# Interleaving the remaining layer-0 modulation projections with context attention at a finer grain

A Trainium2 kernel in raw Bass, reviewed for correctness before it was run.

## The reference

~~~python
import math
import jax
import jax.numpy as jnp
from jax import lax
import numpy as np
D_MODEL = 1024
BATCH = 1
SEQ = 256
DEPTH = 2
GRID_W = 64
CTX_LEN = 256
HEAD_DIM = 64
BLOCK = 128
WINDOW = 128
ROPE_THETA = 10000.0
EPS = 1e-6
NEG_INF = -1e30
N_MOD = 6
MIX_WIDTH = D_MODEL
GROUP_WIDTH = MIX_WIDTH // 4
N_OUT_HEADS = MIX_WIDTH // HEAD_DIM
DIFF_HEADS = GROUP_WIDTH // HEAD_DIM
DIFF_QK_DIM = HEAD_DIM // 2
WIN_HEADS = GROUP_WIDTH // HEAD_DIM
WIN_KV_HEADS = WIN_HEADS // 2
GLOB_HEADS = GROUP_WIDTH // HEAD_DIM
GLOB_KV_HEADS = GLOB_HEADS // 2
HY_CH = GROUP_WIDTH
HY_ORDER = 2
HY_SHORT = 3
HY_BANDS = 16
HY_EMB = 1 + 2 * HY_BANDS
HY_HIDDEN = 64
HY_TARGET = 1e-2
HY_FAST = 0.3
HY_SLOW = 1.5
W_DIFF = 3 * DIFF_HEADS * HEAD_DIM
W_WIN = (WIN_HEADS + 2 * WIN_KV_HEADS) * HEAD_DIM
W_GLOB = (GLOB_HEADS + 2 * GLOB_KV_HEADS) * HEAD_DIM
W_HY = (HY_ORDER + 1) * HY_CH
D_IN = W_DIFF + W_WIN + W_GLOB + W_HY
SPLITS = (W_DIFF, W_DIFF + W_WIN, W_DIFF + W_WIN + W_GLOB)
PEER_HEADS = 8
N_KEYS = 128
N_EXPERTS = N_KEYS * N_KEYS
PEER_TOPK = 16
PEER_DK = 256
PEER_CHUNK = 128
kernel_name = 'hybrid_flow_backbone_peer'
def rmsnorm(x, g):
    xf = x.astype(jnp.float32)
    y = xf * lax.rsqrt(jnp.mean(xf * xf, axis=-1, keepdims=True) + EPS)
    return (y * g).astype(x.dtype)
def modulate(h, shift, scale):
    return h * (1.0 + scale) + shift
def axial_rope(n_tok, dim):
    rows = n_tok // GRID_W
    row = jnp.repeat(jnp.arange(rows, dtype=jnp.float32), GRID_W)
    col = jnp.tile(jnp.arange(GRID_W, dtype=jnp.float32), rows)
    axis_dim = dim // 2
    inv_freq = ROPE_THETA ** (-jnp.arange(0, axis_dim, 2, dtype=jnp.float32) / axis_dim)
    ang = jnp.concatenate([row[:, None] * inv_freq, col[:, None] * inv_freq], axis=-1)
    return jnp.cos(ang), jnp.sin(ang)
def apply_rope(x, cos, sin):
    shape = (1, x.shape[1]) + (1,) * (x.ndim - 3) + (cos.shape[-1],)
    c, s = cos.reshape(shape), sin.reshape(shape)
    x1, x2 = jnp.split(x.astype(jnp.float32), 2, axis=-1)
    return jnp.concatenate([x1 * c - x2 * s, x1 * s + x2 * c], axis=-1).astype(x.dtype)
def sink_softmax(s, sink):
    sink = sink.astype(jnp.float32)
    m = jnp.maximum(jnp.max(s, axis=-1, keepdims=True), sink)
    e = jnp.exp(s - m)
    return e / (jnp.sum(e, axis=-1, keepdims=True) + jnp.exp(sink - m))
def dense_attention(qs, ks, coefs, v, sink=None):
    B_, Lq, H, d = qs[0].shape
    G = v.shape[2]
    R = H // G
    dv = v.shape[-1]
    nb = Lq // BLOCK
    scale = d ** -0.5
    qb = tuple(q.reshape(B_, nb, BLOCK, G, R, d).swapaxes(0, 1) for q in qs)
    sink_b = None if sink is None else sink.reshape(1, G, R, 1, 1)
    def one_block(qblk):
        acc = None
        for q_, k_, coef in zip(qblk, ks, coefs):
            s = jnp.einsum('bqgrd,bkgd->bgrqk', q_, k_, preferred_element_type=jnp.float32) * scale
            p = jax.nn.softmax(s, axis=-1) if sink_b is None else sink_softmax(s, sink_b)
            acc = coef * p if acc is None else acc + coef * p
        return jnp.einsum('bgrqk,bkgd->bqgrd', acc.astype(v.dtype), v)
    o = lax.map(one_block, qb)
    return o.swapaxes(0, 1).reshape(B_, Lq, H, dv)
def window_attention(q, k, v, kc, vc, sink):
    B_, L_, H, d = q.shape
    G = k.shape[2]
    R = H // G
    nb = L_ // BLOCK
    scale = d ** -0.5
    def band(t):
        tb = t.reshape(B_, nb, BLOCK, G, t.shape[-1])
        pad = jnp.zeros_like(tb[:, :1])
        prev = jnp.concatenate([pad, tb[:, :-1]], axis=1)
        nxt = jnp.concatenate([tb[:, 1:], pad], axis=1)
        return jnp.concatenate([prev, tb, nxt], axis=2)
    kb, vb = band(k), band(v)
    qb = q.reshape(B_, nb, BLOCK, G, R, d)
    s_loc = jnp.einsum('bnqgrd,bnkgd->bgrnqk', qb, kb, preferred_element_type=jnp.float32) * scale
    qi = jnp.arange(BLOCK)[:, None]
    kj = jnp.arange(3 * BLOCK)[None, :]
    kpos = (jnp.arange(nb)[:, None, None] - 1) * BLOCK + kj
    valid = (jnp.abs(kj - BLOCK - qi) <= WINDOW) & (kpos >= 0) & (kpos < L_)
    s_loc = jnp.where(valid, s_loc, NEG_INF)
    s_ctx = jnp.einsum('bnqgrd,bkgd->bgrnqk', qb, kc, preferred_element_type=jnp.float32) * scale
    p = sink_softmax(jnp.concatenate([s_ctx, s_loc], axis=-1), sink.reshape(1, G, R, 1, 1, 1))
    p = p.astype(v.dtype)
    n_ctx = kc.shape[1]
    o = (jnp.einsum('bgrnqk,bkgd->bnqgrd', p[..., :n_ctx], vc)
         + jnp.einsum('bgrnqk,bnkgd->bnqgrd', p[..., n_ctx:], vb))
    return o.reshape(B_, L_, H, d)
def gqa_heads(t, n_q, n_kv, g_qk):
    B_, L_, _ = t.shape
    q, k, v = jnp.split(t, [n_q * HEAD_DIM, (n_q + n_kv) * HEAD_DIM], axis=-1)
    q = rmsnorm(q.reshape(B_, L_, n_q, HEAD_DIM), g_qk[0])
    k = rmsnorm(k.reshape(B_, L_, n_kv, HEAD_DIM), g_qk[1])
    return q, k, v.reshape(B_, L_, n_kv, HEAD_DIM)
def diff_attention(p, pc, g_qk, lam_vec, lambda_init, rope, want_ctx):
    def heads(t):
        B_, L_, _ = t.shape
        q, k, v = jnp.split(t, 3, axis=-1)
        q = rmsnorm(q.reshape(B_, L_, DIFF_HEADS, 2, DIFF_QK_DIM), g_qk[0])
        k = rmsnorm(k.reshape(B_, L_, DIFF_HEADS, 2, DIFF_QK_DIM), g_qk[1])
        return q, k, v.reshape(B_, L_, DIFF_HEADS, HEAD_DIM)
    q, k, v = heads(p)
    qc, kc, vc = heads(pc)
    q, k = apply_rope(q, *rope), apply_rope(k, *rope)
    lam_vec = lam_vec.astype(jnp.float32)
    lam = jnp.exp(jnp.sum(lam_vec[0] * lam_vec[1])) - jnp.exp(jnp.sum(lam_vec[2] * lam_vec[3])) + lambda_init
    coefs = (1.0, -lam)
    kk = jnp.concatenate([kc, k], axis=1)
    vv = jnp.concatenate([vc, v], axis=1)
    o = dense_attention((q[..., 0, :], q[..., 1, :]), (kk[..., 0, :], kk[..., 1, :]), coefs, vv)
    if not want_ctx:
        return o, None
    oc = dense_attention((qc[..., 0, :], qc[..., 1, :]), (kc[..., 0, :], kc[..., 1, :]), coefs, vc)
    return o, oc
def short_conv(u, w, b):
    up = jnp.pad(u, ((0, 0), (1, 1), (0, 0)))
    return up[:, :-2] * w[0] + up[:, 1:-1] * w[1] + up[:, 2:] * w[2] + b
def hyena_filters(n_tok, w1, b1, w2, b2, w3, b3, freq):
    t = jnp.linspace(0.0, 1.0, n_tok, dtype=jnp.float32)[:, None]
    w = (2.0 * math.pi / n_tok) * jnp.arange(n_tok, dtype=jnp.float32)[:, None]
    f = jnp.linspace(1e-4, HY_BANDS - 1, HY_BANDS, dtype=jnp.float32)[None, :]
    feat = jnp.concatenate([t, jnp.cos(f * w), -jnp.sin(f * w)], axis=-1)
    hdn = jnp.sin(freq * (feat @ w1 + b1))
    hdn = jnp.sin(freq * (hdn @ w2 + b2))
    filt = (hdn @ w3 + b3).astype(jnp.float32).reshape(n_tok, HY_ORDER, 2, HY_CH)
    deltas = jnp.abs(jnp.linspace(math.log(HY_TARGET) / HY_SLOW, math.log(HY_TARGET) / HY_FAST, HY_CH,
                                  dtype=jnp.float32))
    filt = filt * jnp.exp(-t[:, :, None, None] * deltas)
    fwd, bwd = filt[:, :, 0], filt[:, :, 1]
    kfull = jnp.concatenate([fwd, jnp.zeros_like(fwd[:1]), bwd[1:][::-1]], axis=0)
    return kfull / jnp.sum(jnp.abs(kfull), axis=0, keepdims=True)
def long_conv(z, kf):
    n = z.shape[1]
    zf = jnp.fft.rfft(z.astype(jnp.float32), n=2 * n, axis=1)
    hf = jnp.fft.rfft(kf, n=2 * n, axis=0)
    return jnp.fft.irfft(zf * hf[None], n=2 * n, axis=1)[:, :n].astype(z.dtype)
def hyena(u, conv_w, conv_b, filter_params, bias):
    n = u.shape[1]
    u = short_conv(u, conv_w, conv_b)
    v, x1, x2 = jnp.split(u, 3, axis=-1)
    kfull = hyena_filters(n, *filter_params)
    z = x1 * (long_conv(v, kfull[:, 0]) + bias[0] * v)
    return x2 * (long_conv(z, kfull[:, 1]) + bias[1] * z)
def merge_heads(o, g, w_out, lambda_init):
    B_, L_, _ = o.shape
    oh = rmsnorm(o.reshape(B_, L_, N_OUT_HEADS, HEAD_DIM), g.reshape(N_OUT_HEADS, HEAD_DIM))
    head_scale = jnp.where(jnp.arange(N_OUT_HEADS) < DIFF_HEADS, 1.0 - lambda_init, 1.0)[:, None]
    return (oh * head_scale.astype(oh.dtype)).reshape(B_, L_, MIX_WIDTH) @ w_out
def flat_heads(o):
    return o.reshape(o.shape[0], o.shape[1], -1)
def token_mixing(h, hc, rope_half, rope_full, lambda_init, want_ctx, w_in, g_qk_diff, lambda_diff,
                 g_qk_win, sink_win, g_qk_glob, hy_conv_w, hy_conv_b, hy_filter_params, hy_bias,
                 g_mix_out, w_out):
    pa, pw, pg, ph = jnp.split(h @ w_in, SPLITS, axis=-1)
    pac, pwc, pgc, phc = jnp.split(hc @ w_in, SPLITS, axis=-1)
    oa, oac = diff_attention(pa, pac, g_qk_diff, lambda_diff, lambda_init, rope_half, want_ctx)
    qw, kw, vw = gqa_heads(pw, WIN_HEADS, WIN_KV_HEADS, g_qk_win)
    qwc, kwc, vwc = gqa_heads(pwc, WIN_HEADS, WIN_KV_HEADS, g_qk_win)
    qw, kw = apply_rope(qw, *rope_full), apply_rope(kw, *rope_full)
    ob = window_attention(qw, kw, vw, kwc, vwc, sink_win)
    qg, kg, vg = gqa_heads(pg, GLOB_HEADS, GLOB_KV_HEADS, g_qk_glob)
    qgc, kgc, vgc = gqa_heads(pgc, GLOB_HEADS, GLOB_KV_HEADS, g_qk_glob)
    qg, kg = apply_rope(qg, *rope_full), apply_rope(kg, *rope_full)
    og = dense_attention((qg,), (jnp.concatenate([kgc, kg], axis=1),), (1.0,),
                         jnp.concatenate([vgc, vg], axis=1))
    oh = hyena(ph, hy_conv_w, hy_conv_b, hy_filter_params, hy_bias)
    lat = merge_heads(jnp.concatenate([flat_heads(oa), flat_heads(ob), flat_heads(og), oh], axis=-1),
                      g_mix_out, w_out, lambda_init)
    if not want_ctx:
        return lat, None
    obc = dense_attention((qwc,), (kwc,), (1.0,), vwc, sink=sink_win)
    ogc = dense_attention((qgc,), (kgc,), (1.0,), vgc)
    ohc = hyena(phc, hy_conv_w, hy_conv_b, hy_filter_params, hy_bias)
    ctx_out = merge_heads(jnp.concatenate([flat_heads(oac), flat_heads(obc), flat_heads(ogc), ohc], axis=-1),
                          g_mix_out, w_out, lambda_init)
    return lat, ctx_out
def peer(h, wq, keys, u_tab, v_tab):
    B_, L_, D_ = h.shape
    T = B_ * L_
    xt = h.reshape(T, D_)
    q = (xt @ wq).reshape(T, PEER_HEADS, 2, PEER_DK // 2)
    s = jnp.einsum('thpd,hpkd->thpk', q, keys, preferred_element_type=jnp.float32)
    s_top, i_top = lax.top_k(s, PEER_TOPK)
    cand = (s_top[..., 0, :, None] + s_top[..., 1, None, :]).reshape(T, PEER_HEADS, PEER_TOPK * PEER_TOPK)
    cidx = (i_top[..., 0, :, None] * N_KEYS + i_top[..., 1, None, :]).reshape(T, PEER_HEADS, PEER_TOPK * PEER_TOPK)
    best, pos = lax.top_k(cand, PEER_TOPK)
    experts = jnp.take_along_axis(cidx, pos, axis=-1)
    gate = jax.nn.softmax(best, axis=-1).astype(h.dtype)
    nc = T // PEER_CHUNK
    def one_chunk(args):
        xch, ech, gch = args
        act = jax.nn.gelu(jnp.einsum('chkd,cd->chk', u_tab[ech], xch))
        return jnp.einsum('chk,chkd->cd', gch * act, v_tab[ech])
    out = lax.map(one_chunk, (xt.reshape(nc, PEER_CHUNK, D_),
                              experts.reshape(nc, PEER_CHUNK, PEER_HEADS, PEER_TOPK),
                              gate.reshape(nc, PEER_CHUNK, PEER_HEADS, PEER_TOPK)))
    return out.reshape(B_, L_, D_)
def setup_inputs(seed: int = 0) -> dict:
    key = jax.random.key(seed)
    ks = iter(jax.random.split(key, 40))
    def nrm(shape, s):
        return jax.random.normal(next(ks), shape, jnp.float32) * s
    def gain(shape):
        return 1.0 + nrm(shape, 0.02)
    Ld = DEPTH
    return {
        'x': nrm((BATCH, SEQ, D_MODEL), 1.0),
        'c': nrm((BATCH, D_MODEL), 1.0),
        'ctx': nrm((BATCH, CTX_LEN, D_MODEL), 1.0),
        'c_ctx': nrm((D_MODEL,), 1.0),
        'w_mod': nrm((Ld, D_MODEL, N_MOD * D_MODEL), 0.5 * D_MODEL ** -0.5),
        'b_mod': nrm((Ld, N_MOD * D_MODEL), 0.01),
        'g_norm_mix': gain((Ld, D_MODEL)),
        'w_in': nrm((Ld, D_MODEL, D_IN), D_MODEL ** -0.5),
        'g_qk_diff': gain((Ld, 2, DIFF_QK_DIM)),
        'lambda_diff': nrm((Ld, 4, DIFF_QK_DIM), 0.1),
        'g_qk_win': gain((Ld, 2, HEAD_DIM)),
        'sink_win': nrm((Ld, WIN_HEADS), 0.5),
        'g_qk_glob': gain((Ld, 2, HEAD_DIM)),
        'hy_conv_w': nrm((Ld, HY_SHORT, W_HY), 0.5),
        'hy_conv_b': nrm((Ld, W_HY), 0.02),
        'hy_w1': nrm((Ld, HY_EMB, HY_HIDDEN), HY_EMB ** -0.5),
        'hy_b1': nrm((Ld, HY_HIDDEN), 0.1),
        'hy_w2': nrm((Ld, HY_HIDDEN, HY_HIDDEN), HY_HIDDEN ** -0.5),
        'hy_b2': nrm((Ld, HY_HIDDEN), 0.1),
        'hy_w3': nrm((Ld, HY_HIDDEN, 2 * HY_ORDER * HY_CH), HY_HIDDEN ** -0.5),
        'hy_b3': nrm((Ld, 2 * HY_ORDER * HY_CH), 0.02),
        'hy_freq': 1.0 + nrm((Ld, HY_HIDDEN), 0.1),
        'hy_bias': nrm((Ld, HY_ORDER, HY_CH), 0.5),
        'g_mix_out': gain((Ld, MIX_WIDTH)),
        'w_out': nrm((Ld, MIX_WIDTH, D_MODEL), MIX_WIDTH ** -0.5),
        'g_norm_ffn': gain((Ld, D_MODEL)),
        'peer_wq': nrm((Ld, D_MODEL, PEER_HEADS * PEER_DK), D_MODEL ** -0.5),
        'peer_keys': nrm((Ld, PEER_HEADS, 2, N_KEYS, PEER_DK // 2), (PEER_DK // 2) ** -0.5),
        'peer_u': nrm((Ld, N_EXPERTS, D_MODEL), D_MODEL ** -0.5),
        'peer_v': nrm((Ld, N_EXPERTS, D_MODEL), PEER_HEADS ** -0.5),
    }
def reference(x, c, ctx, c_ctx, w_mod, b_mod, g_norm_mix, w_in, g_qk_diff, lambda_diff, g_qk_win,
              sink_win, g_qk_glob, hy_conv_w, hy_conv_b, hy_w1, hy_b1, hy_w2, hy_b2, hy_w3, hy_b3,
              hy_freq, hy_bias, g_mix_out, w_out, g_norm_ffn, peer_wq, peer_keys, peer_u, peer_v):
    n_tok = x.shape[1]
    rope_half = axial_rope(n_tok, DIFF_QK_DIM)
    rope_full = axial_rope(n_tok, HEAD_DIM)
    xc = ctx
    sc = jax.nn.silu(c)
    scc = jax.nn.silu(c_ctx)
    for i in range(DEPTH):
        want_ctx = i < DEPTH - 1
        lambda_init = 0.8 - 0.6 * math.exp(-0.3 * i)
        m = (sc @ w_mod[i] + b_mod[i])[:, None, :]
        mc = scc @ w_mod[i] + b_mod[i]
        sh1, s1, g1, sh2, s2, g2 = jnp.split(m, N_MOD, axis=-1)
        sh1c, s1c, g1c, sh2c, s2c, g2c = jnp.split(mc, N_MOD, axis=-1)
        h = modulate(rmsnorm(x, g_norm_mix[i]), sh1, s1)
        hc = modulate(rmsnorm(xc, g_norm_mix[i]), sh1c, s1c)
        filt = (hy_w1[i], hy_b1[i], hy_w2[i], hy_b2[i], hy_w3[i], hy_b3[i], hy_freq[i])
        o, oc = token_mixing(h, hc, rope_half, rope_full, lambda_init, want_ctx, w_in[i], g_qk_diff[i],
                             lambda_diff[i], g_qk_win[i], sink_win[i], g_qk_glob[i], hy_conv_w[i],
                             hy_conv_b[i], filt, hy_bias[i], g_mix_out[i], w_out[i])
        x = x + g1 * o
        h2 = modulate(rmsnorm(x, g_norm_ffn[i]), sh2, s2)
        x = x + g2 * peer(h2, peer_wq[i], peer_keys[i], peer_u[i], peer_v[i])
        if want_ctx:
            xc = xc + g1c * oc
            h2c = modulate(rmsnorm(xc, g_norm_ffn[i]), sh2c, s2c)
            xc = xc + g2c * peer(h2c, peer_wq[i], peer_keys[i], peer_u[i], peer_v[i])
    return x
_drawn_inputs = setup_inputs
def setup_inputs(seed=0):
    import zlib
    import numpy as np
    out = dict(_drawn_inputs(seed))
    spreads = {}
    factors = {'g_norm_mix': 4.752,
     'g_qk_diff': 8.0,
     'lambda_diff': 5.602,
     'g_qk_win': 8.0,
     'sink_win': 8.0,
     'g_qk_glob': 8.0,
     'hy_conv_b': 4.398,
     'hy_b3': 6.177,
     'hy_freq': 4.1,
     'g_mix_out': 5.162,
     'g_norm_ffn': 4.665}
    for name, (base, spread) in spreads.items():
        noise = np.random.default_rng([zlib.crc32(name.encode()), seed]).standard_normal(out[name].shape)
        drawn = base * np.exp(spread * noise) if base else spread * noise
        out[name] = jnp.asarray(drawn.astype(out[name].dtype))
    for name, factor in factors.items():
        out[name] = (out[name] * factor).astype(out[name].dtype)
    return out
~~~

## The kernel before

This version passed the check below.

Parts that the change does not touch are left out, as marked.

~~~python
import math
from contextlib import ExitStack
import concourse.bass as bass
import numpy as np
from concourse import mybir
F32 = mybir.dt.float32
U32 = mybir.dt.uint32
I32 = mybir.dt.int32
ALU = mybir.AluOpType
ACT = mybir.ActivationFunctionType
X = mybir.AxisListType.X
P = 128
D = 1024
KC = D // P
DEPTH = 2
SEQ = 256
TT = SEQ // P
HD = 64
EPS = 1e-6
CW = 256
N_MOD = 6
GRID_W = 64
BANDS = 16
CTX, LAT = 0, 1
DQ, WQ, GQ, DK, WGK, DV, WGV, HY0 = range(8)
N_IN = 10
QK_AT = {DQ: 0, DK: 256, WQ: 512, GQ: 768, WGK: 1024}
QK_W = 1280
HEADS = 8
N_KEYS = 128
N_EXPERTS = N_KEYS * N_KEYS
TOPK = 16
NE = HEADS * TOPK
STEP = 4
STEPS = NE // STEP
UR = VR = STEP
IXB = 4
C_BMOD, C_GMIX, C_GFFN, C_GOUT, C_CONVW, C_CONVB, C_HYB, N_COLS = 0, 48, 56, 64, 72, 90, 96, 100
R_GQK, R_SINK, R_LAM, N_ROWS = 0, QK_W, QK_W + 4, QK_W + 4 + 128
T_C32, T_S32, T_C64, T_S64, T_MASK, N_TAB = 0, 16, 32, 64, 96, 224
NFB = 5
SCR = 5120
BANKS = 5
MAGIC = 1.5 * 2.0 ** 23
GELU_C = 0.044715
GELU_S = math.sqrt(2.0 / math.pi)
class Signal:
    def __init__(self, sem, name, ledger, step=1):
        self.sem, self.step, self.n = sem, step, 0
        self.counts = ledger.setdefault(name, {})
    def mark(self, *event):
        self.n += self.step
        self.counts[event or (self.n,)] = self.n
        return self.sem, self.step
    def also(self, *event):
        self.counts[event] = self.n
    def at(self, *event):
        return self.sem, self.counts.get(event, 1)
    def knows(self, *event):
        return event in self.counts
MOD_STEPS = 12
def weight_order():
    order = []
    for l in range(DEPTH):
        early = 2 * mod_early(l)
        order += [("mod", l, j) for j in range(early)]
        for s in (CTX, LAT):
            full = s == LAT or l < DEPTH - 1
            order += [("in", l, j, s) for j in (range(N_IN) if full else (DK, WGK, DV, WGV))]
            if s == CTX:
                order += [("mod", l, j) for j in range(early, N_MOD * D // CW)]
            if full:
                order += [("out", l, j, s) for j in range(D // CW)]
                order += [("wq", l, j, s) for j in range(HEADS)]
    return order
def mod_early(l):
    return MOD_STEPS if l else 4
WS = 3
def product_of(kind, l, j, s=None):
    if kind == "mod":
        return ("mod", l, j // 2) if j % 2 else ("modhalf", l, j // 2)
    return {"in": "in", "out": "out", "wq": "pq"}[kind], l, s, j
def build(nc, dram, ledger):
    ctx = ExitStack()
    with ctx:
        def sb(name, shape, dt=F32):
            return ctx.enter_context(nc.sbuf_tensor(name, shape, dt))
        def signal(name, step=1):
            return Signal(ctx.enter_context(nc.semaphore(name)), name, ledger, step)
        xT = sb("xT", [P, KC, 2 * SEQ])
        hT = sb("hT", [P, KC, SEQ])
        ident = sb("ident", [P, P])
        ones = sb("ones", [P, P])
        zeros = sb("zeros", [P, P])
        half_ones = sb("half_ones", [P, P])
        norm_cols = sb("norm_cols", [P, 2])
        dft = sb("dft", [P, TT, 512])
        idft = sb("idft", [P, 4, SEQ])
        tab = sb("tab", [P, TT, N_TAB])
        cols = sb("cols", [P, DEPTH, N_COLS])
        rows = sb("rows", [P, N_ROWS])
        w_sb = sb("w_sb", [P, WS, KC, CW])
        cvec = sb("cvec", [P, 3, KC, 2])
        modT = sb("modT", [P, DEPTH, 48, 2])
        amix = sb("amix", [P, DEPTH, KC, 2])
        affn = sb("affn", [P, DEPTH, KC, 2])
        gout = sb("gout", [P, KC])
        lam = sb("lam", [P, 64 + 8])
        neglam = sb("neglam", [P, 1])
# ... lines 110 to 127 left out
        rz = sb("rz", [P, 8, 2])
        mixT = sb("mixT", [P, KC, SEQ])
        upad = sb("upad", [P, 6, SEQ + 2])
        zy = sb("zy", [P, 1536])
# ... lines 132 to 170 left out
        cand2 = scratch[:, 2304:2560]
        work = scratch[:, 4608:4608 + P]
        pq = scratch[:, 2560:3584].rearrange("p (a b n) -> p a b n", a=2, b=2)
        pij = scratch[:, 3584:3840].rearrange("p (a n) -> p a n", a=2).bitcast(U32)
# ... lines 175 to 178 left out
        banks = [ctx.enter_context(nc.psum_tensor(f"bank{i}", [P, 512], F32)) for i in range(BANKS)]
        obank = ctx.enter_context(nc.psum_tensor("obank", [P, 512], F32))
        acc = [ctx.enter_context(nc.psum_tensor(f"acc{i}", [P, 512], F32)) for i in range(2)]
# ... lines 182 to 216 left out
        peer_tiles = [(l, s, t) for l, s in passes if is_full(l, s) for t in range(TT)]
        U_0, DIAG_0, V_0 = STEP, 2 * STEP, IXB * STEP
        labels = {}
        def run(engine, work):
            for label in work:
                labels.setdefault(engine, []).append(label)
        def experts(engine, eng, l, s, work, f):
            alive = True
            lag = int(engine == "PE")
            for t in range(TT):
                f["expert_start"](l, s, t)
                at = peer_tiles.index((l, s, t)) * STEPS
                n = 0
                while alive and n < STEPS:
                    if n >= lag:
                        f["expert_steps"](l, s, t, at + n - lag, 1)
                    n += 1
                    label = next(work, None)
                    labels.setdefault(engine, []).append(label)
                    alive = label is not None
                if n and lag:
                    f["expert_steps"](l, s, t, at + n - lag, 1)
                if n % 2:
                    f["expert_steps"](l, s, t, at + n, 1)
                    n += 1
                if n < STEPS:
                    with eng.Fori((at + n) // 2, (at + STEPS) // 2) as i:
                        f["expert_steps"](l, s, t, i, 2)
                f["expert_end"](l, s, t)
            run(engine, work)
        def wait_qk():
            for r in range(2):
                for t in range(TT):
                    yield "qk", r, t
        def layer_start(l, f):
            yield from f["modulation"](l, 0, mod_early(l))
            yield from f["filters"](l)
        def alongside(work, other, every):
            for n, label in enumerate(work):
                yield label
                if n % every == every - 1:
                    label = next(other, None)
                    if label is not None:
                        yield label
            yield from other
        def mixing(l, s, f):
            yield from f["mix_norm"](l, s)
            yield from f["in_proj"](l, s)
            if "qk" in f:
                yield from f["qk"](l, s)
            yield from f["turn_qk"](l, s)
            if is_full(l, s):
                for stage in ("attention", "turn_o", "hyena", "out_proj", "ffn_norm", "peer_queries"):
                    if stage in f:
                        work = f[stage](l, s)
                        if stage == "attention" and (l, s) == (0, CTX):
                            work = alongside(work, f["modulation"](l, mod_early(l), MOD_STEPS), 3)
                        yield from work
        def during_latent(l, f):
            if l + 1 < DEPTH:
                yield from layer_start(l + 1, f)
                yield from mixing(l + 1, CTX, f)
        def whole(engine, eng, f):
            run(engine, layer_start(0, f))
            run(engine, mixing(0, CTX, f))
            for l in range(DEPTH):
                if is_full(l, CTX):
                    f["h_rows"](l, CTX)
                    experts(engine, eng, l, CTX, mixing(l, LAT, f), f)
                else:
                    run(engine, mixing(l, LAT, f))
                f["h_rows"](l, LAT)
                experts(engine, eng, l, LAT, during_latent(l, f), f)
        block = ctx.enter_context(nc.Block())
        @block.sync
        def _(sp):
            for name, dst in (("cvec", cvec[:, 1, :, :]), ("x", None), ("ident", ident[:, :]), ("half_ones", half_ones[:, :]),
                              ("norm_cols", norm_cols[:, :]), ("dft", dft[:, :, :]), ("idft", idft[:, :, :]),
                              ("tab", tab[:, :, :]), ("cols", cols[:, :, :]), ("fw1", fw1[:, :, :]),
                              ("fw2", fw2[:, :, :]), ("fcol", fcol[:, :, :]), ("iota16", iota16[:, :])):
                if name == "x":
                    sp.dma_start(xT[:, :, 0:SEQ], dram["ctx"]).then_inc(*consts_in.mark())
                    sp.dma_start(xT[:, :, SEQ:2 * SEQ], dram["x"]).then_inc(*consts_in.mark("all"))
                else:
                    sp.dma_start(dst, dram[name]).then_inc(*consts_in.mark("all"))
            def load_layer(l):
                if l:
                    sp.wait_ge(*v_ready.at("expert", l - 1, LAT, TT - 1))
                sp.dma_start(rows[:, :], dram["rows"][l, :, :]).then_inc(*rows_in.mark(l))
                sp.dma_start(fdft, dram["fdft"]).then_inc(*filt_in.mark())
                sp.dma_start(decay, dram["decay"]).then_inc(*filt_in.mark())
                sp.dma_start(feat, dram["feat"]).then_inc(*filt_in.mark())
                sp.dma_start(fw3[:, :], dram["fw3"][l, :, :]).then_inc(*filt_in.mark(l))
            order = weight_order()
            for n, (kind, l, j, *s) in enumerate(order):
                if kind == "mod" and j == 0:
                    load_layer(l)
                if kind == "wq" and j == 2:
                    sp.wait_ge(*full.at("out", l, *s, D // CW - 1))
                    sp.dma_start(keys, dram["keys"][l, :, :, :]).then_inc(*keys_in.mark(l, *s))
                if n >= WS:
                    sp.wait_ge(*full.at(*product_of(*order[n - WS])))
                sp.dma_start(w_sb[:, n % WS, :, :], dram[kind][l, j, :, :, :]).then_inc(*weights_in[n % WS].mark(n))
            for c in range(KC):
                sp.wait_ge(*v_ready.at("x_ffn", DEPTH - 1, LAT, TT - 1, c))
                sp.dma_start(dram["y"][c * P:(c + 1) * P, :], xT[:, c, SEQ:2 * SEQ]).then_inc(*out_done.mark(c))
            sp.wait_ge(*out_done.at(KC - 1))
        @block.tensor
        def _(pe):
            mm = pe.matmul
            order = weight_order()
            used = [0]
            pe.sem_inc(v_used.sem, V_0)
            def take(*key):
                n = len(taken)
                if n >= BANKS:
                    pe.wait_ge(*emptied(taken[n - BANKS]))
                taken.append(key)
                return banks[n % BANKS]
            def weights(*what):
                n = used[0]
                assert order[n] == what, (order[n], what)
                used[0] += 1
                pe.wait_ge(*weights_in[n % WS].at(n))
                return w_sb[:, n % WS, :, :]
            def modulation(l, n0, n1):
                pe.wait_ge(*v_ready.at("silu"))
                pe.wait_ge(*consts_in.at("all"))
                def turn(n):
                    pe.wait_ge(*read_s.at("mod", l, n))
                    bank = take("modT", l, n)
                    for i in range(4):
                        ins = pe.transpose(bank[:, 2 * i:2 * i + 2], modrow[:, n % 2, i * P:(i + 1) * P], ident[0:2, 0:2])
                    ins.then_inc(*full.mark("modT", l, n))
                for n in range(n0, n1):
                    bank = take("mod", l, n)
                    for j in range(2):
                        w = weights("mod", l, 2 * n + j)
                        for k in range(KC):
                            ins = mm(bank[0:2, j * CW:(j + 1) * CW], cvec[:, 0, k, :], w[:, k, :],
                                     start=k == 0, stop=k == KC - 1)
                        ins.then_inc(*full.mark("mod" if j else "modhalf", l, n))
                    if n > n0:
                        turn(n - 1)
                        yield "mod", n - 1
                turn(n1 - 1)
                yield "mod", n1 - 1
            def filters(l):
                pe.wait_ge(*filt_in.at(l))
                bank = take("fh1", l)
                mm(bank[0:64, 0:SEQ], fw1[:, l, :], feat, start=True, stop=True).then_inc(*full.mark("fh1", l))
                pe.wait_ge(*s_ready.at("fh1", l))
                bank = take("fh2", l)
                mm(bank[0:64, 0:SEQ], fw2[:, l, :], fh[0:64, :], start=True, stop=True).then_inc(*full.mark("fh2", l))
                pe.wait_ge(*s_ready.at("fh2", l))
                for t in range(TT):
                    for h in range(2):
                        bank = take("filt", l, t, h)
                        mm(bank[:, :], fh[:, t * P:(t + 1) * P], fw3[:, h * 512:(h + 1) * 512],
                           start=True, stop=True).then_inc(*full.mark("filt", l, t, h))
                yield "filt"
                pe.wait_ge(*read_v.at("filt", l, TT - 1, 1))
                for b in range(NFB):
                    bank = take("spec", l, b)
                    n = 0
                    for d in range(2):
                        for t in range(TT):
                            ins = mm(bank[:, :], fdft[:, d * TT + t, b * P:(b + 1) * P], filt[:, t, d:4:2, :],
                                     start=n == 0, stop=n == 3)
                            n += 1
                    ins.then_inc(*full.mark("spec", l, b))
                    yield "spec", b
                pe.wait_ge(*s_ready.at("afilt", l))
                bank = take("fnorm", l)
                for o in range(2):
                    for c in range(2):
                        n = 0
                        for d in range(2):
                            for t in range(TT):
                                ins = mm(bank[:, 2 * o + c:2 * o + c + 1], afilt[:, t, 2 * o + d, c * P:(c + 1) * P],
                                         norm_cols[:, int(d == 1 and t == 0):int(d == 1 and t == 0) + 1],
                                         start=n == 0, stop=n == 3)
                                n += 1
                ins.then_inc(*full.mark("fnorm", l))
                yield "fnorm",
            def norm(which, l, s):
                pe.wait_ge(*v_ready.at("sq", which, l, s))
                bank = take("norm", which, l, s)
                for k in range(KC):
                    ins = mm(bank[:, 0:SEQ], ones[:, :], sq[:, k * SEQ:(k + 1) * SEQ], start=k == 0, stop=k == KC - 1)
                ins.then_inc(*full.mark("norm", which, l, s))
                yield "norm",
            def in_proj(l, s):
                pe.wait_ge(*s_ready.at("h", "mix", l, s))
                for j in range(N_IN) if is_full(l, s) else (DK, WGK, DV, WGV):
                    w = weights("in", l, j, s)
                    bank = take("in", l, s, j)
                    for i in range(2):
                        for k in range(KC):
                            if j < HY0:
                                ins = mm(bank[:, i * CW:(i + 1) * CW], hT[:, k, i * P:(i + 1) * P], w[:, k, :],
                                         start=k == 0, stop=k == KC - 1)
                            else:
                                ins = mm(bank[:, i * CW:(i + 1) * CW], w[:, k, i * P:(i + 1) * P], hT[:, k, :],
                                         start=k == 0, stop=k == KC - 1)
                    ins.then_inc(*full.mark("in", l, s, j))
                    yield "in", j
            def turn_qk(l, s):
                yield from wait_qk()
                pe.wait_ge(*v_step.at("qk", l, s))
                groups = (0, 1), (2, 3), (4, 5, 6, 7), (8, 9)
                for t in range(TT):
                    for g, blocks in enumerate(groups):
                        if not is_full(l, s) and g in (0, 2):
                            continue
                        bank = take("qkT", l, s, t, g)
# ... lines 433 to 436 left out
            def attention(l, s):
# ... lines 438 to 457 left out
                def values(t, h):
                    if h % 4 == 0 and (t, h) != (0, 0):
                        pe.wait_ge(*read_v.at("o", l, s, *units[t * 12 + h - 1]))
                    pe.wait_ge(*read_s.at("pT", l, s, t, h))
# ... lines 462 to 519 left out
            def out_proj(l, s):
                pe.wait_ge(*read_s.at("oT", l, s, TT - 1, 1))
                pe.wait_ge(*v_ready.at("mixT", l, s))
                for j in range(D // CW):
                    w = weights("out", l, j, s)
                    bank = take("out", l, s, j)
                    for i in range(2):
                        for k in range(KC):
                            ins = mm(bank[:, i * SEQ:(i + 1) * SEQ], w[:, k, i * P:(i + 1) * P], mixT[:, k, :],
                                     start=k == 0, stop=k == KC - 1)
                    ins.then_inc(*full.mark("out", l, s, j))
                    yield "out", j
            def peer_queries(l, s):
# ... lines 533 to 541 left out
                for j in range(HEADS):
                    w = weights("wq", l, j, s)
                    bank = take("pq", l, s, j)
                    for i in range(2):
                        for k in range(KC):
                            ins = mm(bank[:, i * SEQ:(i + 1) * SEQ], w[:, k, i * P:(i + 1) * P], hT[:, k, :],
                                     start=k == 0, stop=k == KC - 1)
                    ins.then_inc(*full.mark("pq", l, s, j))
                    if j == 0:
# ... lines 551 to 573 left out
                for g in range(n):
                    for j in range(STEP):
                        pe.wait_ge(v_in[j].sem, i * 16 * n + (16 * g + 16))
                        pe.wait_ge(diag_ready.sem, i * STEP * n + (STEP * g + j + 1 + DIAG_0))
                        mm(acc[0][:, :], diag[:, j, :], vrow[:, j, 0:512], start=False, stop=False, skip_group_check=True)
                        mm(acc[1][:, :], diag[:, j, :], vrow[:, j, 512:D], start=False, stop=False,
                           skip_group_check=True).then_inc(v_used.sem, 1)
            def expert_end(l, s, t):
                for a in range(2):
                    ins = mm(acc[a][:, :], zeros[:, :], h2tok[:, t, 0:512], start=False, stop=True, skip_group_check=True)
                ins.then_inc(*full.mark("acc", l, s, t))
                turn_y(l, s, t)
            def turn_y(l, s, t):
                pe.wait_ge(*s_ready.at("yacc", l, s, t))
                for g in range(2):
                    bank = take("yT", l, s, t, g)
                    for i in range(4):
                        ins = pe.transpose(bank[:, i * P:(i + 1) * P], h2tok[:, t, (4 * g + i) * P:(4 * g + i + 1) * P], ident[:, :])
                    ins.then_inc(*full.mark("yT", l, s, t, g))
            whole("PE", pe, {"modulation": modulation, "filters": filters, "in_proj": in_proj, "turn_qk": turn_qk,
                       "attention": attention, "hyena": hyena, "out_proj": out_proj,
                       "peer_queries": peer_queries, "h_rows": h_rows, "turn_o": turn_o, "mix_norm": lambda l, s: norm("mix", l, s),
                       "ffn_norm": lambda l, s: norm("ffn", l, s),
                       "expert_start": expert_start, "expert_steps": expert_steps, "expert_end": expert_end})
        @block.scalar
        def _(act):
            ac = nc.scalar.activation
            def done(ins, sig=s_step, *event):
                ins.then_inc(*sig.mark(*event))
                act.wait_ge(sig.sem, sig.n)
            act.sem_inc(diag_ready.sem, DIAG_0)
            act.wait_ge(*consts_in.at("all"))
            done(ac(cvec[:, 2, :, :], cvec[:, 1, :, :], ACT.Exp, scale=-1.0), s_ready, "exp_c")
            def modulation(l, n0, n1):
                if l:
                    act.wait_ge(*v_ready.at("expert", l - 1, LAT, TT - 1))
                for n in range(n0, n1):
                    act.wait_ge(*full.at("mod", l, n))
                    if n >= 2:
                        act.wait_ge(*full.at("modT", l, n - 2))
                    bank = bank_of("mod", l, n)
                    done(ac(modrow[:, n % 2, :], bank[0:2, :], ACT.Copy), read_s, "mod", l, n)
                    if n > n0:
                        yield "mod", n - 1
                yield "mod", n1 - 1
            def filters(l):
                act.wait_ge(*v_ready.at("lam", l))
                done(ac(lam[:, 66:68], lam[:, 64:66], ACT.Exp), s_ready, "lam", l)
                for n in (1, 2):
                    act.wait_ge(*v_ready.at(f"fr{n}", l))
                    done(ac(fh[0:64, :], fr, ACT.Sin), s_ready, f"fh{n}", l)
                yield "filt"
                act.wait_ge(*read_v.at("filt", l, TT - 1, 1))
                done(ac(afilt, filt, ACT.Abs), s_ready, "afilt", l)
                for b in range(NFB):
                    act.wait_ge(*full.at("spec", l, b))
                    done(ac(spec[:, b, :, :], bank_of("spec", l, b)[:, :].rearrange("p (o n) -> p o n", o=2), ACT.Copy),
                         read_s, "spec", l, b)
                    yield "spec", b
                yield "fnorm",
            def scaled(which, l, s):
                a, sh = (amix, 0) if which == "mix" else (affn, 24)
                act.wait_ge(*v_ready.at("xn", which, l, s))
                for k in range(KC):
                    ins = ac(hT[:, k, :], hT[:, k, :], ACT.Identity, bias=modT[:, l, sh + k, s:s + 1], scale=a[:, l, k, s:s + 1])
                    ins.then_inc(*(s_ready.mark("h", which, l, s) if k == KC - 1 else s_step.mark()))
                yield "norm",
            def in_proj(l, s):
                for j in range(N_IN) if is_full(l, s) else (DK, WGK, DV, WGV):
                    act.wait_ge(*full.at("in", l, s, j))
                    bank = bank_of("in", l, s, j)[:, :].rearrange("p (i n) -> p i n", i=2)
                    if j in QK_AT:
                        dst = ptok[:, :, QK_AT[j]:QK_AT[j] + CW]
                    elif j < HY0:
                        dst = vtok[:, 2 * s:2 * s + 2, (j - DV) * CW:(j - DV + 1) * CW]
# ... lines 649 to 652 left out
            def turn_qk(l, s):
                yield from wait_qk()
                dests = (qT, 0), (kT, 0), (qT, 2), (kT, 2)
                for t in range(TT):
                    for g, (buf, at) in enumerate(dests):
                        if not is_full(l, s) and g in (0, 2):
                            continue
                        act.wait_ge(*full.at("qkT", l, s, t, g))
# ... lines 661 to 746 left out
                    for j in range(STEP):
                        act.wait_ge(v_used.sem, i * n * STEP + (STEP * (g - 1) + j + 1 + V_0))
                        ac(diag[:, j, :], ident[:, :], ACT.Copy, scale=wexp[:, b, j:j + 1]).then_inc(diag_ready.sem, 1)
            def expert_end(l, s, t):
                act.wait_ge(*full.at("acc", l, s, t))
                for a in range(2):
                    done(ac(h2tok[:, t, a * 512:(a + 1) * 512], acc[a][:, :], ACT.Copy),
                         *((s_ready, "yacc", l, s, t) if a else (s_step,)))
            whole("ACT", act, {"modulation": modulation, "filters": filters, "in_proj": in_proj, "turn_qk": turn_qk,
                       "attention": attention, "hyena": hyena, "out_proj": out_proj,
                       "peer_queries": peer_queries, "h_rows": h_rows, "turn_o": turn_o, "mix_norm": lambda l, s: scaled("mix", l, s),
                       "ffn_norm": lambda l, s: scaled("ffn", l, s),
                       "expert_start": expert_start, "expert_steps": expert_steps, "expert_end": expert_end})
        @block.vector
        def _(dve):
            v = nc.vector
            def done(ins, sig=v_step, *event):
                ins.then_inc(*sig.mark(*event))
                dve.wait_ge(sig.sem, sig.n)
            dve.sem_inc(u_used.sem, U_0)
            def root(x, n, y, t):
                done(v.tensor_scalar(x, x, EPS * n, None, ALU.add))
                done(v.tensor_scalar(y.bitcast(I32), x.bitcast(I32), -0.5, float(0x5F3759DF), ALU.mult, ALU.add))
                for k in range(3):
                    done(v.tensor_tensor(t, y, y, ALU.mult))
                    done(v.scalar_tensor_tensor(t, t, -0.5, x, ALU.mult, ALU.mult))
                    done(v.scalar_tensor_tensor(x if k == 2 else y, t, 1.5, y, ALU.add, ALU.mult))
            done(v.memset(ones[:, :], 1.0))
            done(v.memset(zeros[:, :], 0.0))
            done(v.memset(upad[:, :, :], 0.0))
            done(v.memset(sinke[:, :], 0.0))
            dve.wait_ge(*s_ready.at("exp_c"))
            done(v.tensor_scalar(cvec[:, 2, :, :], cvec[:, 2, :, :], 1.0, None, ALU.add))
            done(v.reciprocal(cvec[:, 2, :, :], cvec[:, 2, :, :]))
            done(v.tensor_tensor(cvec[:, 0, :, :], cvec[:, 1, :, :], cvec[:, 2, :, :], ALU.mult), v_ready, "silu")
            def modulation(l, n0, n1):
                for n in range(n0, n1):
                    dve.wait_ge(*full.at("modT", l, n))
                    bank = bank_of("modT", l, n)[:, 0:8].rearrange("p (c s) -> p c s", c=4)
                    b = cols[:, l, C_BMOD + 4 * n:C_BMOD + 4 * n + 4].unsqueeze(2).to_broadcast([P, 4, 2])
                    done(v.tensor_tensor(modT[:, l, 4 * n:4 * n + 4, :], bank, b, ALU.add), read_v, "modT", l, n)
                    yield "mod", n
                for a, at, g in ((amix, 8, C_GMIX),) * (n0 == 0) + ((affn, 32, C_GFFN),) * (n1 == MOD_STEPS):
                    done(v.tensor_scalar(a[:, l, :, :], modT[:, l, at:at + 8, :], 1.0, math.sqrt(D), ALU.add, ALU.mult))
                    done(v.tensor_tensor(a[:, l, :, :], a[:, l, :, :], cols[:, l, g:g + 8].unsqueeze(2).to_broadcast([P, 8, 2]), ALU.mult))
                if n0:
                    return
                lam0 = 0.8 - 0.6 * math.exp(-0.3 * l)
                done(v.tensor_scalar(gout[:, 0:2], cols[:, l, C_GOUT:C_GOUT + 2], (1.0 - lam0) * math.sqrt(HD), None, ALU.mult))
                done(v.tensor_scalar(gout[:, 2:8], cols[:, l, C_GOUT + 2:C_GOUT + 8], math.sqrt(HD), None, ALU.mult))
                dve.wait_ge(*rows_in.at(l))
                lv = rows[:, R_LAM:R_LAM + 128].rearrange("p (a b d) -> p a b d", a=2, b=2)
                lp = lam[:, 0:64].rearrange("p (a d) -> p a d", a=2)
                done(v.tensor_tensor(lp, lv[:, :, 0, :], lv[:, :, 1, :], ALU.mult))
                done(v.tensor_reduce(lam[:, 64:66], lp, X, ALU.add), v_ready, "lam", l)
                dve.wait_ge(*s_ready.at("lam", l))
                done(v.tensor_tensor(neglam[:, :], lam[:, 67:68], lam[:, 66:67], ALU.subtract))
                done(v.tensor_scalar(neglam[:, :], neglam[:, :], -lam0, None, ALU.add))
                done(v.tensor_scalar(negsink[:, :], rows[:, R_SINK:R_SINK + 4], -1.0, None, ALU.mult))
                for a, b, d in ((0, 512, 32), (512, QK_W, 64)):
                    done(v.tensor_scalar(rows[:, a:b], rows[:, a:b], math.sqrt(d), None, ALU.mult))
            def filters(l):
                dve.wait_ge(*filt_in.at(l))
                done(v.memset(fh[64:65, :], 1.0))
                for n in (1, 2):
                    dve.wait_ge(*full.at(f"fh{n}", l))
                    done(v.tensor_scalar(fr, bank_of(f"fh{n}", l)[0:64, 0:SEQ], fcol[:, l, n - 1:n], fcol[:, l, 2:3],
                                         ALU.add, ALU.mult), read_v, f"fh{n}", l)
                    done(v.tensor_scalar(fn, fr, 1.0 / (2 * math.pi), MAGIC, ALU.mult, ALU.add))
                    done(v.tensor_scalar(fn, fn, MAGIC, None, ALU.subtract))
                    done(v.scalar_tensor_tensor(fr, fn, -6.28125, fr, ALU.mult, ALU.add))
                    done(v.scalar_tensor_tensor(fr, fn, -(2 * math.pi - 6.28125), fr, ALU.mult, ALU.add))
                    done(v.tensor_scalar(fr, fr, 3.1415925, -3.1415925, ALU.min, ALU.max), v_ready, f"fr{n}", l)
                for t in range(TT):
                    for h in range(2):
# ... lines 822 to 832 left out
            def norm(which, l, s):
                xs = xT[:, :, s * SEQ:(s + 1) * SEQ]
                sqv = sq.rearrange("p (k n) -> p k n", k=KC)
                if which == "mix":
                    dve.wait_ge(*read_s.at("spec", l, NFB - 1))
# ... lines 838 to 842 left out
                root(rstd[:, :], D, sq[:, 0:SEQ], sq[:, SEQ:2 * SEQ])
                done(v.tensor_tensor(hT[:, :, :], xs, rstd[:, :].unsqueeze(1).to_broadcast([P, KC, SEQ]), ALU.mult),
                     v_ready, "xn", which, l, s)
                yield "norm",
# ... lines 847 to 883 left out
            def attention(l, s):
# ... lines 885 to 888 left out
                def maxima(t, h):
                    i = (t * 12 + h) % 2
                    scale = (32 if h < 4 else 64) ** -0.5
                    for c in range(2 if h < 4 else 1):
                        dve.wait_ge(*full.at("s", l, s, t, h, c))
                        bank = bank_of("s", l, s, t, h, c)
                        if 4 <= h < 8 and s == LAT:
                            far = bank[:, SEQ + (1 - t) * P:SEQ + (2 - t) * P]
                            m = tab[:, t, T_MASK:T_MASK + P]
# ... lines 898 to 947 left out
            def hyena(l, s):
# ... lines 949 to 957 left out
                for o in range(2):
# ... lines 959 to 972 left out
                    for c in range(2):
# ... lines 974 to 978 left out
                        done(v.tensor_tensor(hy[:, c, :], z, uc[:, 2 + 2 * o + c, :], ALU.mult),
                             *((v_ready, "z", l, s, 1) if c == 1 and o == 0 else (v_step,)))
                    yield "y", o
                done(v.tensor_tensor(hy[:, 2:4, :], hy[:, 0:2, :], hy[:, 0:2, :], ALU.mult), v_ready, "hysq", l, s)
# ... lines 983 to 1006 left out
            def candidates(l, s, h):
                dve.wait_ge(*full.at("ks", l, s, h))
                bank = bank_of("ks", l, s, h)
                for t in range(TT):
                    for half in range(2):
                        i = 2 * t + half
                        ids = idx_a[:, t, half, h, :]
                        top16(bank[:, i * P:(i + 1) * P], work, top8[:, i, :], ids)
                        done(v.max_index(ids[:, 8:16], top8[:, i, 8:16], work),
                             *((read_v, "ks", l, s, h) if i == 3 else (v_step,)))
                    c3 = cand.rearrange("p (a b) -> p a b", a=TOPK)
# ... lines 1018 to 1083 left out
            def add_experts(l, s, t):
                for g in range(2):
# ... lines 1086 to 1092 left out
                    v_ready.also("yT", l, s, t, g)
            whole("DVE", dve, {"modulation": modulation, "filters": filters, "in_proj": in_proj, "turn_qk": turn_qk,
                       "attention": attention, "hyena": hyena, "out_proj": out_proj,
                       "peer_queries": peer_queries, "h_rows": lambda l, s: None, "qk": qk, "mix_norm": lambda l, s: norm("mix", l, s),
# ... lines 1097 to 1183 left out
def layouts(a):
    def chunks(w):
        L, _, n = w.shape
        return np.ascontiguousarray(w.reshape(L, KC, P, n // CW, CW).transpose(0, 3, 2, 1, 4))
    def col(v, n):
        return np.asarray(v).reshape(DEPTH, n, P).transpose(0, 2, 1)
# ... lines 1190 to 1200 left out
    row = np.concatenate([
        np.tile(gd[:, 0], (1, 8)), np.tile(gd[:, 1], (1, 8)), np.tile(gw[:, 0], (1, 4)), np.tile(gg[:, 0], (1, 4)),
        np.tile(gw[:, 1], (1, 2)), np.tile(gg[:, 1], (1, 2)), a["sink_win"], np.asarray(a["lambda_diff"]).reshape(DEPTH, 128)], 1)
    rows = np.ascontiguousarray(np.broadcast_to(row[:, None, :], (DEPTH, P, N_ROWS)))
    cv = np.stack([a["c_ctx"], a["c"][0]], 1).reshape(KC, P, 2).transpose(1, 0, 2)
    keys = np.asarray(a["peer_keys"]).transpose(0, 4, 1, 2, 3).reshape(DEPTH, P, 16, P)
    return {
        "x": a["x"][0].T.reshape(KC, P, SEQ).transpose(1, 0, 2),
        "ctx": a["ctx"][0].T.reshape(KC, P, SEQ).transpose(1, 0, 2),
        "cvec": cv, "cols": cols.transpose(1, 0, 2), "rows": rows,
        "mod": chunks(np.asarray(a["w_mod"])), "in": chunks(w_in), "out": chunks(np.asarray(a["w_out"])),
# ... lines 1212 to 1217 left out
def kernel(**inputs):
    import concourse.bacc as bacc
    from concourse.bass_utils import run_bass_kernel_spmd
    arrays = {n: np.asarray(v) for n, v in inputs.items()}
    arrays = {n: np.ascontiguousarray(v) for n, v in {**constants(), **layouts(arrays)}.items()}
    ledger = {}
    for _ in range(2):
        nc = bacc.Bacc("TRN2", target_bir_lowering=False, num_devices=1)
        dram = {n: nc.dram_tensor(f"in_{n}_dram", v.shape, F32, kind="ExternalInput").ap() for n, v in arrays.items()}
        dram["y"] = nc.dram_tensor("out_0_dram", (D, SEQ), F32, kind="ExternalOutput").ap()
# ... lines 1228 to 1231 left out
~~~

## The change

The eight modulation chunks that remain after the early ones run beside context attention in layer 0. Until now a whole chunk of sixteen matmuls landed after every third attention step. The change cuts each chunk into three pieces at `MOD_CUTS = 5, 10`, so one piece of about five matmuls follows each attention step and the tensor engine's load is even. The scalar and vector engines yield matching `"part"` labels so that all engines keep the same schedule.

~~~diff
--- before.py
+++ after.py
@@ -58,8 +58,9 @@
         return self.sem, self.counts.get(event, 1)
     def knows(self, *event):
         return event in self.counts
 MOD_STEPS = 12
+MOD_CUTS = 5, 10
 def weight_order():
     order = []
     for l in range(DEPTH):
         early = 2 * mod_early(l)
@@ -250,8 +251,11 @@
                     yield "qk", r, t
         def layer_start(l, f):
             yield from f["modulation"](l, 0, mod_early(l))
             yield from f["filters"](l)
+        def mod_parts(n0, n):
+            for at in MOD_CUTS if n0 else ():
+                yield "part", n, at
         def alongside(work, other, every):
             for n, label in enumerate(work):
                 yield label
                 if n % every == every - 1:
@@ -269,9 +273,9 @@
                 for stage in ("attention", "turn_o", "hyena", "out_proj", "ffn_norm", "peer_queries"):
                     if stage in f:
                         work = f[stage](l, s)
                         if stage == "attention" and (l, s) == (0, CTX):
-                            work = alongside(work, f["modulation"](l, mod_early(l), MOD_STEPS), 3)
+                            work = alongside(work, f["modulation"](l, mod_early(l), MOD_STEPS), 1)
                         yield from work
         def during_latent(l, f):
             if l + 1 < DEPTH:
                 yield from layer_start(l + 1, f)
@@ -354,8 +358,10 @@
                         w = weights("mod", l, 2 * n + j)
                         for k in range(KC):
                             ins = mm(bank[0:2, j * CW:(j + 1) * CW], cvec[:, 0, k, :], w[:, k, :],
                                      start=k == 0, stop=k == KC - 1)
+                            if n0 and j * KC + k in MOD_CUTS:
+                                yield "part", n, j * KC + k
                         ins.then_inc(*full.mark("mod" if j else "modhalf", l, n))
                     if n > n0:
                         turn(n - 1)
                         yield "mod", n - 1
@@ -607,8 +613,9 @@
             def modulation(l, n0, n1):
                 if l:
                     act.wait_ge(*v_ready.at("expert", l - 1, LAT, TT - 1))
                 for n in range(n0, n1):
+                    yield from mod_parts(n0, n)
                     act.wait_ge(*full.at("mod", l, n))
                     if n >= 2:
                         act.wait_ge(*full.at("modT", l, n - 2))
                     bank = bank_of("mod", l, n)
@@ -780,8 +787,11 @@
             done(v.reciprocal(cvec[:, 2, :, :], cvec[:, 2, :, :]))
             done(v.tensor_tensor(cvec[:, 0, :, :], cvec[:, 1, :, :], cvec[:, 2, :, :], ALU.mult), v_ready, "silu")
             def modulation(l, n0, n1):
                 for n in range(n0, n1):
+                    for ahead in ([n, n + 1] if n == n0 else [n + 1]):
+                        if ahead < n1:
+                            yield from mod_parts(n0, ahead)
                     dve.wait_ge(*full.at("modT", l, n))
                     bank = bank_of("modT", l, n)[:, 0:8].rearrange("p (c s) -> p c s", c=4)
                     b = cols[:, l, C_BMOD + 4 * n:C_BMOD + 4 * n + 4].unsqueeze(2).to_broadcast([P, 4, 2])
                     done(v.tensor_tensor(modT[:, l, 4 * n:4 * n + 4, :], bank, b, ALU.add), read_v, "modT", l, n)
~~~

## The check

The check is the build for the chip, then a run in the instruction-level simulator with its race detector on. The run must end, and the outputs must be finite and agree with the reference within bounds. The ways it can end:

A. it passes
B. a data race: two accesses to the same memory (SBUF, PSUM or DRAM) that nothing orders, a PSUM bank conflict among them
C. a semaphore race: a wait that different increments can meet, or an increment or clear that is not ordered with a wait and can change what the wait sees
D. deadlock or hang: instructions wait on each other for ever, whether the build finds the cycle, the simulator stops, or the run times out
E. NaN or inf turns up in an output or on the way
F. wrong values: finite, but they differ from the reference by more than the check allows
G. a read of memory that was never written or still holds another tile's data, or an access out of bounds
H. the build refuses the kernel: no space, an operand or instruction that the hardware rules do not allow, or a check of the builder such as low-precision accumulation
I. the chip stops the program with an error

## The review, before the run

**Labels.** PE yields part(4,5), part(4,10), part(5,5), part(5,10), mod 4, part(6,5), part(6,10), mod 5, and so on to mod 10 and mod 11.
- ACT yields `mod_parts(n0, n)` before each copy and gives the same list.
- DVE yields the parts of 4 and 5 first, then those of `n + 1` before `"mod", n`. That is again the same list.
- The total is 8 × 2 + 8 = 24 labels.
- Calls with `n0 == 0`, which include all of layer 1, yield no parts. Safe.

**Weights.** `w` is now held across yields. SP refills a slot only after `full.at(*product_of(...))`, and `modhalf` and `mod` are still marked after the last matmul that reads the slot. Attention uses no streamed weights, and `alongside` drains the rest before `out_proj`. The order assertion holds.

**`modrow`.** It has two slots. ACT waits for `full.at("modT", l, n - 2)` before it overwrites one. Unchanged and safe.

**Accumulation.** A group now stays open while PE does other work. That work writes other banks, and a `start` clears written-bits only in its own bank. The `start` for `j == 1` comes after the `j == 0` half is complete. Values are safe.

**Producer and consumer positions.** PE finishes mod n in the same interval in which ACT waits for it. `turn(n - 1)` precedes the label before which DVE waits for `modT`. No cycle arises from these waits alone.

**PSUM ring: least trusted.** `take` hands out five banks strictly in order and blocks on `emptied(taken[n - BANKS])`. Before the change, `take("mod", l, n)` and the mark of `full("mod", l, n)` had no attention between them. Now `yield "part", n, j * KC + k` runs two attention steps while the bank is held and cannot be emptied. ACT empties it only after `act.wait_ge(*full.at("mod", l, n))`, and PE marks that event after the second cut. At most four takes are therefore allowed in those two steps.

**Takes per attention step.** PE's attention body is mostly left out, but the visible parts constrain it.
- `maxima` reads `bank_of("s", l, s, t, h, c)` for `c in range(2 if h < 4 else 1)`, so a differential head uses two score banks and any other head one.
- `values` waits for `read_s.at("pT", l, s, t, h)`, so each unit also has a transposed-probability bank. It needs up to 512 columns in the latent pass. `obank` holds the outputs and `acc` belongs to the experts, so it comes from the ring.
- That makes three takes for a differential unit and two for the others.
- The old cadence of 3 for 8 chunks and the new cadence of 1 for 24 labels both fit 24 units, `t * 12 + h`, at one label each.

**Trace.** After attention step 0, PE takes mod 4 at ring index m, issues six matmuls and yields.
- Step 1 takes m+1, m+2 (two score banks) and m+3 (pT).
- PE issues five more matmuls and yields part(4,10).
- Step 2 takes m+4, and its next score bank is m+5, the same physical bank as m.
- `pe.wait_ge(*emptied(("mod", 0, 4)))` then needs ACT's copy. The copy needs `full("mod", 0, 4)`, which needs the five matmuls that PE has queued behind this wait.

If scores run two units ahead, the pair still makes 3 + 2 = 5 takes and reaches m+5. Ordinary heads make 2 + 2 = 4 and just fit, so only the differential heads fail. The pattern would return at t = 1, where mod 8 is held over steps 12 and 13.

The ledger supplies counts over two builds and would not notice the cycle. The run would stop with PE, ACT and DVE waiting. The escape is an attention body that yields once per score map or keeps pT outside the ring; the visible unit structure argues against both.

**Chances.** A 0.17, B 0.02, C 0.01, D 0.75, E 0.01, F 0.02, G 0.01, H 0.01, I 0.00.

Forecast: D

## The result

The version deadlocked.

~~~text
DeadlockException: Deadlock detected!
simulate(): machine quiescent with 12 timeline(s) still parked — deadlock:
  core 0 I-113: parked on SemWait { wait: SyncWait { sync_type: semaphore, id: 107, ant_name: Some("full"), wait_mode: sem_ge_imm, wait_value: Some(54), wait_reg: None }, receive_overhead_ns: 0 }
  core 0 I-15045: parked on SemWait { wait: SyncWait { sync_type: semaphore, id: 112, ant_name: Some("v_ready"), wait_mode: sem_ge_imm, wait_value: Some(57), wait_reg: None }, receive_overhead_ns: 35 }
  core 0 I-15047: parked on DeviceAcquire { device: Engine { engine: Pool, component: WAIT_STAGE }, role: OTHER, parts: DeviceParts { mask: 65535, mode: 0 } }
  core 0 I-5836: parked on SemWait { wait: SyncWait { sync_type: semaphore, id: 112, ant_name: Some("v_ready"), wait_mode: sem_ge_imm, wait_value: Some(13), wait_reg: None }, receive_overhead_ns: 4 }
  core 0 I-744: parked on DeviceAcquire { device: Engine { engine: PE, component: WAIT_STAGE }, role: OTHER, parts: DeviceParts { mask: 65535, mode: 0 } }
  core 0 I-744: parked on SemWait { wait: SyncWait { sync_type: semaphore, id: 109, ant_name: Some("read_s"), wait_mode: sem_ge_imm, wait_value: Some(36), wait_reg: None }, receive_overhead_ns: 29 }
  core 0 I-746: parked on DeviceAcquire { device: Engine { engine: PE, component: WAIT_STAGE }, role: OTHER, parts: DeviceParts { mask: 65535, mode: 0 } }
  core 0 I-8608: parked on SemWait { wait: SyncWait { sync_type: semaphore, id: 107, ant_name: Some("full"), wait_mode: sem_ge_imm, wait_value: Some(51), wait_reg: None }, receive_overhead_ns: 7 }
  core 0 I-8610: parked on DeviceAcquire { device: Engine { engine: DVE, component: WAIT_STAGE }, role: OTHER, parts: DeviceParts { mask: 65535, mode: 0 } }
  core 0 I-8612: parked on DeviceAcquire { device: Engine { engine: DVE, component: WAIT_STAGE }, role: OTHER, parts: DeviceParts { mask: 65535, mode: 0 } }
  Core 0: DVE waits for PE, PE waits for ACT, ACT waits for DVE.
  The program has branches, so an instruction said to be still to come may never run.
  Core 0: DVE is stuck at I-8608 (TensorReduce, kernel.py:909): full (Sem107) is 50 and must be >= 51. PE I-744 (Matmult, kernel.py:455) would add 1, but PE is stuck at it; 483 more instructions would add to it.
  Core 0: PE is stuck at I-744 (Matmult, kernel.py:455): read_s (Sem109) is 33 and must be >= 36. ACT I-5837 (Activation, kernel.py:686) would add 1, but comes 1 instruction after I-5836, where ACT is stuck; 284 more instructions would add to it.
[cut]
~~~

## The repair

A later version passed the same check. Against the failing version:

~~~diff
--- before.py
+++ after.py
@@ -347,19 +347,19 @@
                 pe.wait_ge(*v_ready.at("silu"))
                 pe.wait_ge(*consts_in.at("all"))
                 def turn(n):
                     pe.wait_ge(*read_s.at("mod", l, n))
                     bank = take("modT", l, n)
                     for i in range(4):
                         ins = pe.transpose(bank[:, 2 * i:2 * i + 2], modrow[:, n % 2, i * P:(i + 1) * P], ident[0:2, 0:2])
                     ins.then_inc(*full.mark("modT", l, n))
                 for n in range(n0, n1):
-                    bank = take("mod", l, n)
+                    bank = acc[n % 2] if n0 else take("mod", l, n)
                     for j in range(2):
                         w = weights("mod", l, 2 * n + j)
                         for k in range(KC):
                             ins = mm(bank[0:2, j * CW:(j + 1) * CW], cvec[:, 0, k, :], w[:, k, :],
                                      start=k == 0, stop=k == KC - 1)
                             if n0 and j * KC + k in MOD_CUTS:
                                 yield "part", n, j * KC + k
                         ins.then_inc(*full.mark("mod" if j else "modhalf", l, n))
                     if n > n0:
@@ -612,19 +612,19 @@
             done(ac(cvec[:, 2, :, :], cvec[:, 1, :, :], ACT.Exp, scale=-1.0), s_ready, "exp_c")
             def modulation(l, n0, n1):
                 if l:
                     act.wait_ge(*v_ready.at("expert", l - 1, LAT, TT - 1))
                 for n in range(n0, n1):
                     yield from mod_parts(n0, n)
                     act.wait_ge(*full.at("mod", l, n))
                     if n >= 2:
                         act.wait_ge(*full.at("modT", l, n - 2))
-                    bank = bank_of("mod", l, n)
+                    bank = acc[n % 2] if n0 else bank_of("mod", l, n)
                     done(ac(modrow[:, n % 2, :], bank[0:2, :], ACT.Copy), read_s, "mod", l, n)
                     if n > n0:
                         yield "mod", n - 1
                 yield "mod", n1 - 1
             def filters(l):
                 act.wait_ge(*v_ready.at("lam", l))
                 done(ac(lam[:, 66:68], lam[:, 64:66], ACT.Exp), s_ready, "lam", l)
                 for n in (1, 2):
                     act.wait_ge(*v_ready.at(f"fr{n}", l))
~~~

## Which parts matter

Each of these was run through the same check:

- only the part of the repair at lines 356 to 356 (from `bank = take("mod", l, n)`) of the failing version: failed with a data race ("PsumBankConflict: PSUM bank conflict (core 0): PE WRITE(bank0) and the earlier Activation READ(bank0) both use PSUM bank 0, partitions 0-31, and nothing orders them: the earlier instruction is Activation instruction #49 and engine PE is only synchronized with Activation instructions through #48. Two engines may not access one 2048-byte PSUM bank within the same 32-partition quadrant at the same time, reads included and whether or not their bytes overlap (here partitions 0-1 on Activation and 0-127 on PE): the bank is one single-ported RAM per partition a")
- only the part of the repair at lines 621 to 621 (from `bank = bank_of("mod", l, n)`) of the failing version: deadlocked, as before

## Why

The fault is a ring bank held open across a yield. `bank = take("mod", l, n)` takes one of the five banks of PE's shared ring. The new `yield "part", n, j * KC + k` then hands control back to attention twice before the chunk is finished.

PE's code order for the first late chunk, n = 4, is:

1. Attention step 0.
2. `take("mod", 0, 4)` at ring index m, then matmuls 0 to 5.
3. Attention step 1.
4. Matmuls 6 to 10.
5. Attention step 2.
6. Matmuls 11 to 15, followed by `full.mark("mod", ...)`.

`take` reuses banks strictly in order and first runs `pe.wait_ge(*emptied(taken[n - BANKS]))`. The take at m+5 therefore needs mod 4's bank emptied. If that take falls within steps 1 and 2, PE must wait for a copy of a product it has not finished.

ACT's order is step 0, part, step 1, part, step 2, then `act.wait_ge(*full.at("mod", l, n))` and the copy that marks `read_s`. The copy thus comes after ACT's own share of step 2 as well as after PE's last five matmuls.

The tool reports the cycle as follows.
- PE is stuck at I-744, waiting for `read_s` to go from 33 to 36.
- The next ACT increment, I-5837, comes one instruction after I-5836, which waits for `v_ready` >= 13.
- The tool has ACT waiting for DVE. DVE is stuck at a TensorReduce on `full` >= 51.
- I-744 is the matmul that would make `full` 51.

Line 909 falls in DVE's attention code, just after the printed start of `maxima`, whose waits are on score banks. So PE cannot write a score until ACT empties a bank, and ACT cannot reach that point until DVE has reduced the score.

The number 50 fits the first late chunk. The printed PE code marks `full` 35 times before `turn_qk`. Eight qkT groups make 43 if each marks once, which lies in lines left out. Seven marks more is too early for a second late chunk.

The repair has two lines. `bank = acc[n % 2] if n0 else take("mod", l, n)` on PE moves the late chunks' matmul products out of the ring, so no attention take waits for their copy; the `modT` takes in `turn` stay in the ring. The same choice on ACT makes the copy read the bank PE wrote. The partial runs decide their roles:
- The ACT line alone still deadlocks, because PE still holds the ring bank.
- The PE line alone removes the deadlock but fails with `PsumBankConflict` on bank 0. The message has an Activation read of partitions 0-1, which fits ACT still copying `bank[0:2, :]` from a ring bank that PE now uses for other work.

So PE's line breaks the cycle and ACT's line is needed to go with it. Together they cure the fault rather than silence the check. `n0` is non-zero only beside layer 0's context attention, before any expert work uses `acc`. Reuse is ordered: chunk n + 2 follows `turn(n)`, which waits for `read_s.at("mod", l, n)`. The cuts, the cadence of 1 and the `part` labels all stay in the passing version.

Some points stay open. The tool does not name the event behind `read_s` 36. Three increments ahead fits two reads of ACT's attention step followed by the mod copy, but ACT's attention lines are left out. The exact takes per step are not shown either. Whether the cuts at another cadence would also hang was not run.

## On a chip

A chip would hang in the same way, since the waits form a cycle that no timing can break. This rests on the code and the tool's cycle, and on the Trainium skill's page "Debugging Trainium Hangs", which lists an unsatisfiable set of semaphore waits as a cause of kernel hangs.

## The review in hindsight

The forecast was right. The deciding step was to notice that the yield "runs two attention steps while the bank is held and cannot be emptied", and then to count that five banks leave four takes. Its estimate of three takes for a differential unit put the block at a score bank of step 2. That agrees with DVE being stuck in a TensorReduce in its attention code.

One detail differs from the report. The review closed the cycle between PE and ACT alone: "The copy needs `full("mod", 0, 4)`, which needs the five matmuls that PE has queued behind this wait." That dependency holds in the code, but ACT had not reached that wait. It was held earlier, at `v_ready` >= 13, by DVE waiting for the score PE could not write. The order in `alongside` showed this: ACT runs its own attention step before resuming `modulation`, so its softmax work stands in front of the copy. The earlier line that producer and consumer positions give no cycle "from these waits alone" held, because the ring's waits were treated separately.

## What to carry to other kernels

When a generator gains a yield, list every slot it holds at that yield, and count how many slots of the same ring the interleaved work takes before control returns. A ring that recycles strictly in order can keep a slot open for at most its depth minus one further takes. Place the emptying instruction in its own engine's program order as well, since work queued ahead of it can close the cycle through a third engine. When moving such a product to another bank, change producer and consumer together: here one side alone still deadlocked, and the other side alone raced.
